# Hybrid layer: attention and gated convolution, output projection, gated feed-forward

A Trainium2 kernel in Tile, and a series of changes to it. Each change is traced through the code, then its result is given.

Weights stream by DMA from the sync queue into six slots of `sw_in`; ScalarE and VectorE split each piece into a high and a low part in `sw_split`, and TensorE forms three matmuls per tile into PSUM. The first phase interleaves pieces of head 0's K and Q products through `steps`; later products take whole pieces of eight tiles through `product`, and most convolution weights and the feed-forward weights go through seven-product block pairs. Work that belongs between matmuls, such as `x_scale`, the norms, `attend`, `sums` and `mix`, is queued with `after` and traced by `tick`, which runs once per row tile of a product. The framework orders accesses to the same bytes as the code traces them, and a pool tile waits for a free slot of its tag at its first write.

## The inputs

The reference program's inputs, by name, type and shape:

~~~text
x: float32 [1, 512, 2048]
meta_tokens: float32 [16, 2048]
g_mix: float32 [1, 2048]
w_in: float32 [1, 2048, 6144]
g_q: float32 [1, 128]
g_k: float32 [1, 128]
conv_w: float32 [1, 3, 1024]
g_attn_out: float32 [1, 1024]
g_conv_out: float32 [1, 1024]
w_out: float32 [1, 2048, 2048]
g_ffn: float32 [1, 2048]
w_gate: float32 [1, 2048, 5632]
w_up: float32 [1, 2048, 5632]
w_down: float32 [1, 5632, 2048]
~~~

## The kernel

This version passes the check below. Parts that the changes do not touch are left out, as marked.

~~~python
import math
from contextlib import ExitStack, nullcontext
import concourse.bass as bass
import concourse.tile as tile
from concourse import mybir
from concourse.masks import make_identity
from concourse._compat import with_exitstack
F32 = mybir.dt.float32
F32R = mybir.dt.float32r
AF = mybir.ActivationFunctionType
ALU = mybir.AluOpType
PSUM = bass.MemoryType.PSUM
P = 128
D = 2048
SEQ = 512
META = 16
L = META + SEQ
HEADS = 8
FF = 5632
KT = D // P
FT = FF // P
CHUNKS = (4, 6, 6, 6)
T2 = SEQ // 2
EPS = 1e-6
Q0 = [0, 112, 240, 368, 496]
@with_exitstack
def hybrid_layer(ctx: ExitStack, tc: tile.TileContext, xT, w_in, w_out, w_gu, w_down, vecs, out):
    nc = tc.nc
    ve, sc, gp, pe = nc.vector, nc.scalar, nc.gpsimd, nc.tensor
    def open_pool(name, bufs=1, **kw):
        return tc.alloc_tile_pool(name=name, bufs=bufs, reuse_waits="tile", **kw)
    keep = ctx.enter_context(tc.tile_pool(name="keep", bufs=1))
# ... lines 33 to 41 left out
    def t512(cols=SEQ, tag="t", bufs=6):
        n_tmp[0] += 1
        return tmp.tile([P, cols], F32, tag=tag, bufs=bufs, name=f"tmp{n_tmp[0]}")
    def small(name):
        return sm.tile([P, 512], F32, tag="sm", name=name)
    vec = keep.tile([P, 75], F32, name="vec")
# ... lines 48 to 50 left out
    g_att, g_cnv = vec[:, 32:40], vec[:, 40:48]
    g_q, g_k = vec[:, 48:49], vec[:, 49:50]
    cw = vec[:, 50:74]
    ones = const.tile([P, P], F32, name="ones")
    ve.memset(ones, 1.0)
    one = const.tile([P, 1], F32, name="one")
    ve.memset(one, 1.0)
    warm = small("warm")
    for i in range(10):
        pe.matmul(warm[:, :P], ones, ones, start=True, stop=True)
    ident = const.tile([P, P], F32, name="ident")
    make_identity(nc, ident)
    later = const.tile([P, P], F32, name="later")
# ... lines 64 to 67 left out
    carry = const.tile([P, P], F32R, name="carry")
    ve.tensor_copy(carry, later)
    ve.tensor_copy(carry[0:1, :], ones[0:1, :])
    ones_r = keep.tile([P, P], F32R, name="ones_r")
    ve.tensor_copy(ones_r, ones)
    later_r = const.tile([P, P], F32R, name="later_r")
    ve.tensor_copy(later_r, later)
    gq_s = const.tile([P, 1], F32, name="gq_s")
    ve.tensor_scalar(gq_s, g_q, 1.0 / math.sqrt(P), None, ALU.mult)
    acc_h = hpool.tile([P, SEQ], F32, name="acc_h")
    hpool.tile([P, 24], F32, name="pad_h")
    sw_in = sw.tile([P, 6 * 8 * P], F32, name="sw_in")
    sw_split = sw.tile([P, 6 * 8 * P], F32R, name="sw_split")
    def w_place(t, n, i):
        return t[:, i * n * P : (i + 1) * n * P]
    FIRST = ((0, 2), (2, 4), (4, 8), (8, 12), (12, 16))
    CB = 2
    OUT_TILES = [k + 8 * half for k in range(8) for half in (1, 0)]
    groups_w = [
        [w_in[c, b] for c in (16, *(c + j for j in range(1, HEADS) for c in (8, 0, 16)), 32, 40, *range(24, 24 + CB)) for b in range(2)],
        [w_out[OUT_TILES[2 * i + t], b] for i in range(KT // 2) for t, b in (((0, 0), (1, 0), (0, 1), (1, 1)) if not i else ((0, 0), (0, 1), (1, 0), (1, 1)))],
    ]
    assert all(len(g) % 4 == 0 for g in groups_w)
    pairs = []
    for j in range(1, HEADS):
        pairs.append((8, [w_in[c + j, b] for b in range(2) for c in (32, 40)]))
        if j >= CB and j % 2:
            pairs.append((8, [w_in[c, b] for b in range(2) for c in (23 + j, 24 + j)]))
    CONV = len(pairs)
    def gate_up(f):
        return 8, [w_gu[n, f, k] for k in range(2) for n in range(2)]
    def two_down(j, n):
        return 2 * n, [
            w_down[4 * j + m : 4 * j + m + 3 : 2, k, :, : n * P].rearrange("t p c -> p t c") for k in range(2) for m in range(2)
        ]
    for f in range(FT):
        pairs.append(gate_up(f))
    k0 = CHUNKS[0]
    for j in range(KT // 4):
        pairs.append(two_down(j, k0))
    for n in CHUNKS[1:]:
        for j in range(KT // 2):
            pairs.append((n, [w_down[2 * j + m, k][:, k0 * P : (k0 + n) * P] for k in range(2) for m in range(2)]))
        k0 += n
    QUADS = ("11", "12", "22", "21")
    SIX = CONV + FT + KT // 4
    pieces = [("first", a, b) for a, b in FIRST for _ in range(2)]
    n_first = len(pieces)
    pieces += [("wide", 0, i) for i in range(len(groups_w[0]))]
    pieces += [("pair", i, s) for i in range(CONV) for s in range(7)]
    pieces += [("wide", 1, i) for i in range(len(groups_w[1]))]
    pieces += [("pair", i, s) for i in range(CONV, len(pairs)) for s in range(7)]
    quads, sums, split_w, used, wide, raws = {}, {}, [], [0], {}, []
    S_AHEAD = 2
    READ_FIRST = (*range(CONV + 9, CONV + 13), *range(CONV + FT, SIX))
    latest, opened, cast, put_off = [None], [None], [None], []
    def load_first(i):
        _, a, b = pieces[i]
        at = w_place(sw_in, 8, 2 + (i + 1) % 2 * 2 + a // 8)
        raws.append(at[:, a % 8 * P : (a % 8 + b - a) * P])
        src = w_in[i % 2 * -8 + 8, a // 8][:, a % 8 * P : (a % 8 + b - a) * P]
        tc.keep_in_program_order(nc.sync.dma_start(raws[i], src))
    def quad_place(i, q):
        m = QUADS.index(q)
        return w_place(sw_in, pairs[i][0], m if i < SIX else (4 * (i - SIX) + m) % 6)
    def load_quad(i, q):
        if i < len(pairs):
            n, srcs = pairs[i]
            quads[i, q] = quad_place(i, q)
            src, dst = srcs[("11", "12", "21", "22").index(q)], quads[i, q]
            if len(src.shape) == 3:
                dst = dst.rearrange("p (t c) -> p t c", t=2)
            nc.sync.dma_start(dst, src)
    def load_wide(g, i):
        if i < len(groups_w[g]):
            wide[g, i] = w_place(sw_in, 8, i % 4)
            return nc.sync.dma_start(wide[g, i], groups_w[g][i])
        load_quad((0, CONV)[g], QUADS[i % 4])
    def load_next(i, q):
        m = QUADS.index(q)
        if i == CONV - 1:
            load_wide(1, m)
        elif i < SIX:
            load_quad(i + 1, q)
            if i + 1 == SIX and m == 3:
                load_quad(SIX + 1, QUADS[0])
        else:
            load_quad(i + 1 + (m + 2) // 4, QUADS[(m + 2) % 4])
    def split_quad(src, n, half=None, later=False):
        if half is None:
            at = (len(split_w) + 1) % (S_AHEAD + 1) * 16 * P
            hi, lo = (sw_split[:, at + i * n * P : at + (i + 1) * n * P] for i in range(2))
        else:
            at = half * 8 * P
            hi, lo = (sw_split[:, at + i * 4 * P : at + (i * 4 + n) * P] for i in range(2))
        cast[0] = sc.copy(hi, src)
        def low():
            latest[0] = ve.tensor_tensor(lo, src, hi.bitcast(F32), ALU.subtract)
        if not later:
            low()
        split_w.append((hi, lo))
        return low
    def add_quads(i, name, a, b):
        n = pairs[i][0]
        sums[name] = w_place(sw_in, n, (4 if n == 8 else 6) + ((name == "t3") ^ i % 2))
        return ve.tensor_tensor(sums[name], a, b, ALU.add)
    def add_t3(i, b):
        t3 = add_quads(i, "t3", b["12"], b["22"])
        if i == CONV + 1:
            tc.keep_in_program_order(t3)
        load_next(i, "12")
    def add_last(i, b):
        ve.tensor_tensor(sums["t2"], sums["t2"], b["21"], ALU.add)
        load_next(i, "21")
    FIRST_ORDER = (5, 0, 1, 2, 3, 4, 6)
    def read_first(i):
        return tc.issue_after(opened[0].ins) if i in READ_FIRST else nullcontext()
    def prepare():
        kind, i, s = pieces[len(split_w)]
        with tc.high_priority():
            if kind == "first":
                at = len(split_w)
                split_quad(raws[at], s - i, at % 6)
                if at + 1 == n_first:
                    for i in (2, 3):
                        tc.keep_in_program_order(load_wide(0, i))
                return
            if kind == "wide":
                split_quad(wide[i, s], 8)
                load_wide(i, s + 4)
                return
            n, swapped = pairs[i][0], i in (0, CONV)
# ... lines 200 to 202 left out
            if s == 0:
                if i - 1 in (0, CONV):
                    low = split_quad(b["11"], n, later=True)
                    def rest():
                        low()
                        if i - 1 == CONV:
                            add_quads(i, "t1", b["11"], b["12"])
                        load_next(i, "11")
                    put_off.append(rest)
                    if i - 1 != CONV:
                        add_quads(i, "t1", b["11"], b["12"])
                    return
                with read_first(i - 1):
                    split_quad(b["11"], n)
                    add_quads(i, "t1", b["11"], b["12"])
                load_next(i, "11")
            elif s == 1:
                with read_first(i - 1):
                    split_quad(sums["t1"], n)
                    sums["t2"] = sums["t1"]
                    latest[0] = ve.tensor_tensor(sums["t2"], sums["t2"], b["22"], ALU.add)
                    if not swapped:
                        add_t3(i, b)
            elif s == 2:
                split_quad(sums["t2"], n)
                if swapped:
                    with tc.issue_after(latest[0].ins):
                        add_t3(i, b)
            elif s == 3:
# ... lines 232 to 259 left out
    waiting = []
    def after(k_tiles, work):
        waiting.append([k_tiles, work])
    def tick():
        for w in waiting:
            w[0] -= 1
        while any(w[0] <= 0 for w in waiting):
            w = next(w for w in waiting if w[0] <= 0)
            waiting.remove(w)
            w[1]()
    def product_steps(parts, acts, n):
        k, last = 0, n - 1
        while k <= last:
            hi, lo = next_w()
            ws = [(hi[:, a : a + P], lo[:, a : a + P]) for a in range(0, hi.shape[-1], P)]
            for n_part, (ps, a, b) in enumerate(parts):
                for i, (wh, wl) in enumerate(ws):
                    ah, al = acts[k + i]
                    pe.matmul(ps, wh, ah[:, a:b], start=k + i == 0, stop=False)
                    for w, x in ((wl, ah), (wh, al)) if used[0] <= n_first else ((wh, al), (wl, ah)):
                        pe.matmul(ps, w, x[:, a:b], start=False, stop=k + i == last and x is (al if used[0] <= n_first else ah))
                    if (n_part * len(ws) + i + 1) % len(parts) == 0:
                        tick()
            k += len(ws)
            yield
    def product(parts, acts):
        for _ in product_steps(parts, acts, len(acts)):
            pass
    def split(hi, lo, src, eng=ve):
        return sc.copy(hi, src), eng.tensor_tensor(lo, src, hi.bitcast(F32), ALU.subtract)
    def rsqrt(dst, v, n, y=None, t=None, eng=ve, times=None):
        y = t512(n, "r", 3) if y is None else y
        t = t512(n, "r", 3) if t is None else t
        sc.activation(y[:, :n], v, AF.Ln)
        sc.activation(y[:, :n], y[:, :n], AF.Exp, scale=-0.5)
        last = sc.activation(t[:, :n], y[:, :n], AF.Square)
        if times is not None:
            eng.tensor_tensor(y[:, :n], y[:, :n], times, ALU.mult)
        eng.scalar_tensor_tensor(t[:, :n], t[:, :n], -0.5, v, ALU.mult, ALU.mult)
        eng.scalar_tensor_tensor(dst, t[:, :n], 1.5, y[:, :n], ALU.add, ALU.mult)
        return last
    def square_sum(acc, src, first, s=None, eng=gp):
        if first:
            sc.activation(acc, src, AF.Square)
        else:
            s = t512(src.shape[-1], "r", 3)[:, : src.shape[-1]] if s is None else s
            sc.activation(s, src, AF.Square)
            eng.tensor_tensor(acc, acc, s, ALU.add)
    dram = ctx.enter_context(tc.tile_pool(name="dram", bufs=1, space=bass.MemoryType.DRAM))
    accp = open_pool("accp")
    xpool = open_pool("xpool", KT, side="right")
    H = L // 2
    n_tiles = [npool.tile([P, 2, L + 48], F32R, name=f"n{k}")[:, :, 40:] for k in range(KT)]
    n_parts = [[t[:, part] for part in range(2)] for t in n_tiles]
    npool.tile([P, 52], F32, name="pad_n")
    n_hl = []
    accs = [rpool.tile([P, L], F32, name=f"acc_x{i}") for i in range(2)]
    acc = accs[0]
    ms, r, eps_r2, r2 = accs[1], rpool.tile([P, L], F32, name="r"), accs[1], acc
    def x_scale():
        ve.tensor_tensor(acc, acc, accs[1], ALU.add)
        for a in (0, H):
            ps = small(f"ssx{a}")
            pe.matmul(ps[:, :H], ones, acc[:, a : a + H], start=True, stop=True)
            ve.tensor_scalar(ms[:, a : a + H], ps[:, :H], 1.0 / D, EPS, ALU.mult, ALU.add)
        rsqrt(r, ms, L)
        gp.tensor_scalar(eps_r2, ms, EPS, 0.0, ALU.mult, ALU.add)
        gp.tensor_tensor(r2, r, r, ALU.mult)
    xts = []
    def load_x(k):
        xts.append(xpool.tile([P, L], F32, tag="xt", name=f"xt{k}"))
        nc.sync.dma_start(xts[k], xT[k])
    def split_x(k):
        nh, nl = (t[:, :L] for t in n_parts[k])
        g = g_mix[:, k : k + 1]
        sc.activation(nh, xts[k], AF.Copy, scale=g)
        ve.scalar_tensor_tensor(nl, xts[k], g, nh.bitcast(F32), ALU.mult, ALU.subtract)
        n_hl.append((nh, nl))
    def square_x(k):
        if k < 2:
            sc.activation(accs[k], xts[k], AF.Square)
        else:
            s = t512(L, "r", 3)
            sc.activation(s, xts[k], AF.Square)
            ve.tensor_tensor(accs[k % 2], accs[k % 2], s, ALU.add)
    def flat(ps):
        return ps.rearrange("p a b -> p (a b)")[:, T2 : T2 + L]
    def parts_of_all(ps):
        return [(ps[:, 0, T2:], 0, T2), (ps[:, 1, : L - T2], T2, L)]
    def two(t):
        return t.rearrange("p (a b) -> p a b", a=2)
    def read_qk(ps, g, cols):
        raw = t512(L, "e", 2)[:, :cols]
        s = t512(L, "e2", 2)[:, :cols]
        sc.activation(s, ps, AF.Square)
        last = sc.activation(raw, ps, AF.Copy, scale=g)
        return raw, s, cols, last
    pk0 = pp.tile([P, 2, 512], F32, tag="pp", name="pk0")
    pq0 = pp.tile([P, 2, 512], F32, tag="pp", name="pq0")
    steps = [
        product_steps(parts_of_all(pk0), n_hl, KT),
        product_steps([(pq0[:, 0, :], META, L)], n_hl, KT),
    ]
    for a, b in FIRST:
        for i in range(2):
            load_first(len(raws))
            if a == i == 0:
                load_x(0)
        for k in range(max(a, 1), b):
            load_x(k)
    with tc.high_priority(1 << 20):
        for i in range(2):
            tc.keep_in_program_order(load_wide(0, i))
    for a, b in FIRST:
        for k in range(a, b):
            split_x(k)
        for step in steps:
            next(step)
    read_k0, read_q0 = read_qk(flat(pk0), g_k, L), read_qk(pq0[:, 0, :], gq_s, SEQ)
    for k in range(6):
        square_x(k)
    with tc.issue_after(read_k0[3].ins):
        for k in range(6, KT):
            square_x(k)
    after(16, x_scale)
    xpool.release()
    apool = open_pool("apool", side="right")
    kns = [apool.tile([P, 640], F32, name=f"kn{i}") for i in range(1)]
    for t in kns:
        gp.memset(t[:, L:640], 0.0)
    apool.tile([P, 1344], F32, tag="sp", name="first_sp")
    accp.tile([P, 48], F32, name="pad_acc")
    acc_c = accp.tile([P, SEQ], F32, name="acc_c")
    acc_a = accp.tile([P, SEQ], F32, name="acc_a")
    N = T2 + 2
    C0 = META - 2
    mpool = open_pool("mpool")
    def host(m, name):
        return mpool.tile([P, 8 * N + (48 if m == 0 else 0)], F32R, tag=f"m{m}", name=name)
    hosts = [host(m, f"host{m}") for m in range(2)]
    lent = {}
    for t, row in zip(hosts, ((("kh", 384), ("kl", 384), ("sh", L), ("sl", L)), (("qh", SEQ), ("ql", SEQ), ("bh", 288), ("bl", 288)))):
        at = 0
        for tag, n in row:
            lent[tag] = t[:, at : at + n]
            at += n
    stpool = open_pool("stpool")
    mix_dram = [dram.tile([P, 4, 4, 2 * N], F32R, name=f"mix_dram{m}") for m in range(2)]
    MIX_AT = (1, 2, 0, 3)
    xpool2 = open_pool("xpool2")
    oa_dram = [dram.tile([P, 2, SEQ], F32R, name=f"oa_dram{h}") for h in range(HEADS)]
    def stage(name):
        return stpool.tile([P, 4 * N], F32R, tag="st_o", bufs=2, name=name)
    xs = {}
    def load_mix(k):
        xs[k] = xpool2.tile([P, 4, N], F32, tag="x", name=f"x_mix{k}")
        for m in range(4):
            at = C0 + m % 2 * T2
            tc.keep_in_program_order(nc.sync.dma_start(xs[k][:, m], xT[k + m // 2 * 8][:, at : at + N]))
    def mix_x(k):
        x = xs[k]
        for i in range(2):
            sc.activation(x[:, 2 * i : 2 * i + 2], x[:, 2 * i : 2 * i + 2], AF.Copy, scale=g_mix[:, k + 8 * i : k + 8 * i + 1])
        a0, a1, b0, b1 = (x[:, m] for m in range(4))
        ve.tensor_tensor(b1, b1, a1, ALU.subtract)
        ve.tensor_tensor(a1, a0, a1, ALU.subtract)
        ve.scalar_tensor_tensor(a0, b1, -1.0, a0, ALU.mult, ALU.subtract)
        ve.scalar_tensor_tensor(b0, a0, -1.0, b0, ALU.mult, ALU.subtract)
        for m in (2, 0):
            st = stage(f"st_x{k}_{m}").rearrange("p (a b n) -> p a b n", a=2, b=2)
            split(st[:, :, 0], st[:, :, 1], x[:, m : m + 2])
            gp.dma_start(mix_dram[k // 4][:, 2 - m : 4 - m, k % 4], st.rearrange("p a b n -> p a (b n)"))
    def qk_norm(read, dst, parts_of, name, at=("sh", "sl")):
        raw, s, cols = read[:3]
        sh, sl = (lent[t][:, :cols] for t in at)
        dst = raw if dst is None else dst
        cuts = [(0, cols)] if cols == SEQ else [(0, T2), (T2, L)]
        split(sh, sl, s)
        def finish():
            v = t512(L, "v", 2)[:, :cols]
            for a, b in cuts:
                q = small(f"ss_{name}{a}")[:, : b - a]
                pe.matmul(q, ones_r, sh[:, a:b], start=True, stop=False)
                pe.matmul(q, ones_r, sl[:, a:b], start=False, stop=True)
                ve.scalar_tensor_tensor(
                    v[:, a:b], q, 1.0 / P, eps_r2[:, L - cols + a : L - cols + b], ALU.mult, ALU.add
                )
            rsqrt(dst, v, cols, times=raw)
            hi, lo, n = parts_of
            split(hi, lo, dst[:, :n])
        return finish
    selected = [None]
    SEG = [(0, 512), (512, 912), (912, 1344)]
    def head(h):
        if h:
            pk = pp.tile([P, 2, 512], F32, tag="pp", name=f"pk{h}")
            product(parts_of_all(pk), n_hl)
        read = read_qk(flat(pk), g_k, L) if h else read_k0
        kn = kns[0]
        kh, kl = lent["kh"], lent["kl"]
        after(8 if h else 19, qk_norm(read, kn[:, :L], (kh, kl, 384), f"k{h}"))
        if h:
            load_mix(h - 1)
            pq = pp.tile([P, 2, 512], F32, tag="pp", name=f"pq{h}")
            product([(pq[:, 0, :], META, L)], n_hl)
        read = read_qk(pq[:, 0, :], gq_s, SEQ) if h else read_q0
        qn, qh, ql = read[0], lent["qh"], lent["ql"]
        after(9 if h else 22, qk_norm(read, None, (qh, ql, SEQ), f"q{h}", ("sh", "sl") if h else ("qh", "ql")))
        pv = pp.tile([P, 2, 512], F32, tag="pp", name=f"pv{h}")
        product(parts_of_all(pv), n_hl)
        vt = t512(L, "e", 2)
        with tc.high_priority(0 if h else 1 << 20):
            ve.tensor_tensor(vt[:, :L], flat(pv), r, ALU.mult)
        after(6 if h else 15, lambda: attend(h, kn, kh, kl, qn, qh, ql, vt))
    def attend(h, kn, kh, kl, qn, qh, ql, vt):
        ta, tb = small(f"va{h}"), small(f"vb{h}")
        for b in range(4):
            pe.transpose(ta[:, b * P : (b + 1) * P], vt[:, b * P : (b + 1) * P], ident)
        pe.transpose(tb[:16, :P], vt[:, 512:L], ident)
        vh = apool.tile([P, 384], F32R, tag="vh", name=f"vh{h}")
        vl = apool.tile([P, 384], F32R, tag="vl", name=f"vl{h}")
        v32 = apool.tile([P, 256], F32, tag="v32", name=f"v32{h}")
# ... lines 482 to 485 left out
        for b in (2, 1, 0):
            zs[b] = z = small(f"z{h}_{b}")
            kk, q0 = slice(b * P, (b + 1) * P), Q0[b]
            n = SEQ - q0
            pe.matmul(z[:, :n], kh[:, kk], qh[:, q0:], start=True, stop=False)
            pe.matmul(z[:, :n], kh[:, kk], ql[:, q0:], start=False, stop=False)
            pe.matmul(z[:, :n], kl[:, kk], qh[:, q0:], start=False, stop=True)
            if b == 2:
                pe.matmul(z[:, 272:416], kn[:, 384:512], qn[:, 368:], start=True, stop=True)
                pe.matmul(z[:, 416:432], kn[:, 512:640], qn[:, 496:], start=True, stop=True)
        lw = apool.tile([P, 1344], F32, tag="lw", name=f"lw{h}")
        sp = apool.tile([P, 1344], F32, tag="sp", name=f"sp{h}")
        lb = apool.tile([P, 1344], F32, tag="lb", name=f"lb{h}")
        def causal(t, s):
            regions = {0: [(0, 112, 16)], 1: [(0, P, 0)], 2: [(0, P, 0), (272, 400, 0), (416, 432, 0)]}
            for a, b, base in regions[s]:
                v = t[:, SEG[s][0] + a : SEG[s][0] + b]
                selected[0] = gp.affine_select(
                    out=v, in_=v, pattern=[[1, b - a]], compare_op=ALU.is_gt, fill=0.0,
                    base=base, channel_multiplier=-1,
                )
        hl, ws = [None] * 3, [None] * 3
        for s in (2, 1, 0):
            a, b = SEG[s]
# ... lines 510 to 516 left out
            th = apool.tile([P, b - a], F32R, tag=f"th{s}", name=f"sph{h}_{s}")
            tl = apool.tile([P, b - a], F32R, tag=f"tl{s}", name=f"spl{h}_{s}")
# ... lines 519 to 530 left out
        def sums(s):
            a, b = SEG[s]
            th, tl = hl[s]
            c = small(f"c{h}_{s}")
            if s == 2:
                pe.matmul(c[:, :432], later_r, th, start=True, stop=False)
                pe.matmul(c[:, :432], later_r, tl, start=False, stop=False)
                pe.matmul(c[:, P:416], ones_r, bh, start=False, stop=False)
                pe.matmul(c[:, P:416], ones_r, bl, start=False, stop=True)
            else:
                pe.matmul(c[:, : b - a], carry, th, start=True, stop=False)
                pe.matmul(c[:, : b - a], carry, tl, start=False, stop=True)
            if s:
                n, (a0, b0) = SEQ - Q0[s], SEG[s - 1]
                th, tl = hl[s - 1]
                ve.tensor_tensor(lw[0:1, b0 - n : b0], c[0:1, :n], sp[0:1, a : a + n], ALU.add)
                split(th[0:1, :], tl[0:1, :], lw[0:1, a0:b0])
                after(6, lambda: sums(s - 1))
            ve.tensor_tensor(lb[:, a:b], lb[:, a:b], c[:, : b - a], ALU.subtract)
            sc.activation(lw[:, a:b], lb[:, a:b], AF.Exp)
            causal(lw, s)
            n = (512, 400, 272)[s]
            th = apool.tile([P, b - a], F32R, tag=f"th{s}", name=f"wh{h}_{s}")
            tl = apool.tile([P, b - a], F32R, tag=f"tl{s}", name=f"wl{h}_{s}")
            split(th[:, :n], tl[:, :n], lw[:, a : a + n])
            ws[s] = (th[:, :n], tl[:, :n])
            if s == 0:
                after(11, lambda: mix(ws))
        def mix(ws):
            o = small(f"o{h}")
            for b in range(3):
                kk, q0 = slice(b * P, (b + 1) * P), Q0[b]
# ... lines 563 to 569 left out
            st = stage(f"st_o{h}")[:, : 2 * SEQ].rearrange("p (a b) -> p a b", a=2)
            hi = sc.activation(st[:, 0], o, AF.Copy, scale=g)
            lo = ve.scalar_tensor_tensor(st[:, 1], o, g, st[:, 0].bitcast(F32), ALU.mult, ALU.subtract)
            square_sum(acc_a, o, h == 0, eng=ve)
            gp.dma_start(oa_dram[h], st)
            if h < HEADS - 1:
                with tc.issue_after(hi.ins), tc.issue_after(lo.ins):
                    mix_x(h)
        after(14, lambda: sums(2))
    for h in range(HEADS):
        head(h)
    def token_scale(acc, dst, count, name, work, eng=ve, in_order=False, later=False):
        sh, sl = work[:2]
        with tc.high_priority(1 << 20 if in_order else 0):
            split(sh, sl, acc, eng)
            ps = small(f"ss_{name}")
            first_sum = pe.matmul(ps, ones_r, sh, start=True, stop=False)
            if in_order:
                tc.keep_in_program_order(first_sum)
            pe.matmul(ps, ones_r, sl, start=False, stop=True)
        def rest(v, y, t):
            ve.tensor_scalar(v, ps, 1.0 / count, EPS, ALU.mult, ALU.add)
            return rsqrt(dst, v, SEQ, y, t, eng)
        return rest if later else rest(*work[2:])
    def cu_product(name):
        ps = pp.tile([P, 2, 512], F32, tag="pp", name=name)
        product([(ps[:, t, :N], C0 + t * T2, C0 + t * T2 + N) for t in range(2)], n_hl)
        return ps
    def conv3(y, cu, j):
        sc.activation(y, cu[:, :SEQ], AF.Copy, scale=cw[:, 3 * j : 3 * j + 1])
        for t in (1, 2):
            ve.scalar_tensor_tensor(y, cu[:, t : t + SEQ], cw[:, 3 * j + t : 3 * j + t + 1], y, ALU.mult, ALU.add)
    def gated(p, j, y, gb, s):
        ve.tensor_tensor(p, y, gb, ALU.mult)
        square_sum(acc_c, p, j == 0, s, ve)
        sc.activation(p, p, AF.Copy, scale=g_cnv[:, j : j + 1])
    load_mix(7)
    after(19, lambda: mix_x(7))
    pc = cu_product("pc0")
    cu0 = t512(L, "e", 2)[:, : SEQ + 2]
    ve.tensor_tensor(cu0[:, :T2], pc[:, 0, :T2], r2[:, C0 : C0 + T2], ALU.mult)
    ve.tensor_tensor(cu0[:, T2:], pc[:, 1, :N], r2[:, C0 + T2 :], ALU.mult)
    pu = cu_product("pu0")
    ve.tensor_tensor(cu0[:, :T2], pu[:, 0, :T2], cu0[:, :T2], ALU.mult)
    ve.tensor_tensor(cu0[:, T2:], pu[:, 1, :N], cu0[:, T2:], ALU.mult)
    y0 = t512(L, "e2", 2)[:, :SEQ]
    conv3(y0, cu0, 0)
    pb = pp.tile([P, 2, 512], F32, tag="pp", name="pb0")
    product([(pb[:, 0, :], META, L)], n_hl)
    gb0 = t512(L, "v", 2)[:, :SEQ]
    ve.tensor_tensor(gb0, pb[:, 0, :], r[:, META:], ALU.mult)
    assert not waiting
    def mixed_view(t):
        return t[:, : 8 * N].rearrange("p (k a n) -> p k a n", k=4, a=2)
    def load_mixed(t, i, m):
        with tc.high_priority(1 << 20):
            return gp.dma_start(t.rearrange("p k a n -> p k (a n)"), mix_dram[m][:, MIX_AT[i]])
    mixed = [[mixed_view(host(m, f"mixed1_{m}")) for m in range(2)]]
    with tc.issue_after(selected[0].ins):
        for m in range(2):
            load_mixed(mixed[0][m], 0, m)
# ... lines 631 to 634 left out
    ocpool.tile([P, 48], F32, name="pad_oc")
    def oc_slot(i, dt, name):
        return ocpool.tile([P, SEQ], dt, tag=f"oc{i}", name=name)
    OC_ORDER = (0, 1, 2, 3, 4, 5, 7, 6)
    ocf = {0: oc_slot(0, F32, "p0")}
    gated(ocf[0], 0, y0, gb0, t512(L, "r", 3)[:, :SEQ])
    tmp.release()
    const.release()
    mixp = open_pool("mixp")
    mixed += [[mixp.tile([P, 4, 2, N], F32R, name=f"mixed{i}_{m}") for m in range(2)] for i in (2, 3)]
    for i in (1, 2):
        for m in range(2):
            load = load_mixed(mixed[i][m], i, m)
            if i > 1 or m:
                tc.keep_in_program_order(load)
    ctmp = open_pool("ctmp", side="right")
    def raw_block(kh, th, a=0, n=N):
        at = C0 + th * T2 + a
        return lambda part, k: n_parts[k + 8 * kh][part][:, at : at + n]
    def mixed_block(t, a=0, n=N):
        return lambda part, k: t[k // 4][:, k % 4, part, a : a + n]
    def last_block(a=0, n=N):
        return lambda part, k: n_parts[k][part][:, C0 + N + a : C0 + N + a + n]
    def conv_acts(a=0, n=N):
        return [
            raw_block(0, 0, a, n),
            *(mixed_block(t, a, n) for t in mixed),
            last_block(a, n),
            raw_block(1, 0, a, n),
            raw_block(1, 1, a, n),
        ]
    CN = SEQ + 2
    gb1 = oc_slot(7, F32, "gb1")
    pb = pp.tile([P, 2, 512], F32, tag="pp", name="pb1")
    product([(pb[:, 0, :], META, L)], n_hl)
    ve.tensor_tensor(gb1, pb[:, 0, :], r[:, META:], ALU.mult)
    sm.release()
    pp.release()
    xyz = open_pool("xyz", 2, space=PSUM)
    sm = open_pool("sm2", 1, space=PSUM)
    for k in range(8):
        tc.keep_in_program_order(gp.dma_start(n_tiles[k][:, :, C0 + N : C0 + 2 * N], mix_dram[k // 4][:, MIX_AT[3], k % 4].rearrange("p (a n) -> p a n", a=2)))
    sides_c = ctmp.tile([P, 3, N], F32, name="sides_c")
    def wide_product(parts, acts):
        hi, lo = next_w()
        for ps, a, b in parts:
            for n, (k, ah, al) in enumerate(acts):
                kk = slice(k * P, (k + 1) * P)
                pe.matmul(ps, hi[:, kk], ah[:, a:b], start=n == 0, stop=False)
                pe.matmul(ps, hi[:, kk], al[:, a:b], start=False, stop=False)
                pe.matmul(ps, lo[:, kk], ah[:, a:b], start=False, stop=n == 7)
                if b == SEQ:
                    tick()
    def block_product(ps, act, start):
        hi, lo = next_w()
        i = pieces[used[0] - 1][1]
        m = max(1, ps.shape[-1] // T2)
        cols = ps.shape[-1] // m
        n = pairs[i][0] // m
        for j in range(m):
            p, skip = ps[:, j * cols : (j + 1) * cols], m > 1 or not start
            for k in range(n):
                kk = slice((j * n + k) * P, (j * n + k + 1) * P)
                ah, al = act(0, k), act(1, k)
                opening = pe.matmul(p, hi[:, kk], ah, start=start and j == k == 0, stop=False, skip_group_check=skip)
                if j == k == 0:
                    tc.keep_in_program_order(opening)
                pe.matmul(p, hi[:, kk], al, start=False, stop=False, skip_group_check=skip)
                pe.matmul(p, lo[:, kk], ah, start=False, stop=k == n - 1, skip_group_check=skip)
    between = []
    def go_between():
        if between:
            with tc.high_priority(), tc.issue_after(latest[0].ins):
                between.pop(0)()
    def pair_product(acts, cols, out2, side, fifth=None, hook=None):
        i = pieces[used[0]][1]
        def bank(name):
            return xyz.tile([P, 512], F32, tag=name, name=f"{name}{i}")[:, :cols]
        def read_out(dst, src):
            with tc.high_priority(1 << 20 if i in (CONV, CONV + 1) else 0):
                sc.copy(dst, src)
        y, z, x = bank("y"), bank("z"), bank("x")
        p1, p5, u2 = side
        first = i in (0, CONV)
        if first:
            block_product(y, acts[5], True)
            go_between()
# ... lines 722 to 739 left out
        while put_off:
            with tc.high_priority(), tc.issue_after(opened[0].ins):
                put_off.pop()()
        if fifth:
            fifth()
        if not first:
            block_product(y, acts[5], True)
        return y, lambda: (block_product(x, acts[6], False), x)[1]
    def conv_pair(j, fifth=None):
        u = ctmp.tile([P, CN], F32, tag="cu", bufs=2, name=f"cu{j}")
# ... lines 750 to 756 left out
        ocf[j] = ctmp.tile([P, SEQ], F32, tag="work0", name="y6") if j == 6 else oc_slot(min(j, 6), F32, f"y{j}")
        conv3(ocf[j], u, j)
    def gate_pair(j):
        b1 = ctmp.tile([P, CN], F32, tag="cu", bufs=2, name=f"b{j}")[:, :SEQ]
        b0 = ctmp.tile([P, CN], F32, name=f"b{j - 1}", tag="b0")[:, :SEQ]
# ... lines 762 to 771 left out
    def scale_a():
        w = [ctmp.tile([P, SEQ], F32R, tag=f"work{i}", name=f"acc_{i}") for i in (1, 2)]
        waiting_a.append(token_scale(acc_a, acc_a, 1024, "a", w, ve, True, True))
    def scale_a_rest():
        waiting_a.pop()(*(ctmp.tile([P, SEQ], F32, tag=f"work{i}", name=f"work_a{i}") for i in range(3)))
# ... lines 777 to 790 left out
    oa_last = oapool.tile([P, 4, 2, SEQ], F32R, name="oa_last")
# ... lines 792 to 794 left out
    oc_hi = oapool.tile([P, HEADS, SEQ], F32R, name="oc_hi")
# ... lines 796 to 806 left out
    def slots(pool, dt, m, n, name, **kw):
        c = 2 * m * n * T2
        t = pool.tile([P, c + 64], dt, name=name, **kw)
        t = t[:, 4 : 4 + c].rearrange("p (s a k t) -> p s a k t", s=m, a=2, k=n)
        return [t[:, s] for s in range(m)]
    def slot(pool, dt, n, tag, name):
        return slots(pool, dt, 1, n, name, tag=tag)[0]
    def pad(pool, n):
        pool.tile([P, n // 4], F32, name=f"pad_{pool.name}")
# ... lines 816 to 819 left out
    fx = {i: dram.tile([P, 2, 8, T2], F32R, name=f"fx{i}") for i in (4, 6)}
    def wide_tmp(tag, dt=F32, bufs=1):
        n_tmp[0] += 1
        return hbuf.tile([P, SEQ], dt, tag=tag, bufs=bufs, name=f"w{n_tmp[0]}")
    def scale_c():
        w = (wide_tmp("st", F32R, 2), wide_tmp("st", F32R, 2), t2, wide_tmp("h", bufs=2), t1)
        token_scale(acc_c, acc_c, 1024, "c", w)
    t1, t2 = (w_place(sw_in, 8, 5)[:, n * SEQ : (n + 1) * SEQ] for n in range(2))
    def load_f(s, n):
        for part in range(2):
            gp.dma_start(acts[s][:, part, :n], fx[s][:, part, :n], max_dma_last_dim=4096)
    ps_out = []
    def out_tile():
        i = len(ps_out)
        ps_out.append([[(xyz.tile([P, 512], F32, tag=t, name=f"po{i}{t}"), 0, SEQ)] for t in ("x", "z")])
        if i == KT - 1:
            z, y = ps_out[i][1][0][0], xyz.tile([P, 512], F32, tag="y", name=f"po{i}y")
            ps_out[i][1] = [(y[:, T2:], T2, SEQ), (z[:, :T2], 0, T2)]
# ... lines 838 to 843 left out
    for i, j in enumerate(OUT_TILES):
# ... lines 845 to 850 left out
        if i == KT - 2:
# ... lines 852 to 856 left out
            sides = fp.tile([P, 3 * T2], F32, name="sides")
# ... lines 858 to 861 left out
            def new_places(i):
                p, m = groups[i]
                for n, t in enumerate(slots(rings_p[p], F32R, m, 6, f"ring{i}", tag=f"ring{i}")):
                    ring[i + n] = t
            def ring_place():
                n_ring[0] += 1
                return ring[(n_ring[0] - 1) % 12]
# ... lines 869 to 876 left out
        if half == 1:
            src = hbuf.tile([P, 6, T2], F32, tag="src", name=f"src{k}")
        def residual(eng):
            ve.tensor_tensor(t1, ps[0][0][0], acc_a, ALU.mult)
            eng.tensor_tensor(hj, hj, t1, ALU.add)
            for o, a, b in ps[1]:
                ve.tensor_tensor(t2[:, a:b], o, acc_c[:, a:b], ALU.mult)
                eng.tensor_tensor(hj[:, a:b], hj[:, a:b], t2[:, a:b], ALU.add)
                blks = src[:, 2 * half + a // T2 : 2 * half + b // T2]
                sc.activation(blks, hj[:, a:b].rearrange("p (a t) -> p a t", t=T2), AF.Copy, scale=g_ffn[:, j : j + 1])
                if a:
                    late_block()
        def split_f(s, i):
            split(acts[s][:, 0, k], acts[s][:, 1, k], src[:, i])
        def late_block():
            ve.tensor_tensor(src[:, 4], src[:, 3], src[:, 1], ALU.subtract)
            split_f(1, 4)
        def third_block():
            ve.scalar_tensor_tensor(src[:, 4], src[:, 4], -1.0, src[:, 0], ALU.mult, ALU.subtract)
            split_f(2, 4)
        def fourth_block():
            ve.scalar_tensor_tensor(src[:, 5], src[:, 4], -1.0, src[:, 2], ALU.mult, ALU.subtract)
            if i < KT - 1:
                ve.tensor_tensor(src[:, 1], src[:, 0], src[:, 1], ALU.subtract)
            split_f(3, 5)
        def fifth_block():
            ve.tensor_tensor(src[:, 1], src[:, 0], src[:, 1], ALU.subtract)
            split_f(4, 1)
            square_sum(acc_h, hj, False, wide_tmp("h", bufs=2), ve)
            hbuf.release()
            nonlocal apool
            apool = open_pool("apool")
# ... lines 909 to 930 left out
        (gp if i < KT - 1 else nc.sync).dma_start(out[j], hj)
    assert not waiting
    acts = [acts[s] for s in range(7)]
    def ffn_pair(acts, c1, c2, fifth=None, hook=None):
        cols = c1.shape[-1]
        side = [sides[:, n * T2 : n * T2 + cols] if cols == T2 or not n else c2[:, 2 - n] for n in range(3)]
        views = [lambda part, k, t=t: t[:, part, k] for t in acts]
        y, last = pair_product(views, cols, [c2[:, t] for t in range(2)], side, fifth, hook)
        ve.tensor_tensor(c1[:, 0], y, side[0], ALU.add)
        return last()
    gu_pool = open_pool("gu_pool", 2)
    def h_scale():
        w = apool.tile([P, 5, SEQ], F32R, tag="s5", name="work_r")
        a, b = apool.tile([P, 2, SEQ], F32, tag="odd", name="work_a"), apool.tile([P, SEQ], F32, tag="even", name="work_b")
        rest = token_scale(acc_h, acc_h, D, "h", (w[:, 0], w[:, 1]), ve, True, True)
        waiting_h.append(lambda: rest(a[:, 0], a[:, 1], b))
    waiting_h = []
    def h_scale_rest():
        with tc.issue_after(opened[0].ins):
            last = waiting_h.pop()()
        with tc.issue_after(last.ins):
            sc.preload_act_table_set("silu_and_others")
    r_h = two(acc_h)
    fd = [[dram.tile([P, 2, n, T2], F32R, name=f"fd{c}_{s}") for s in range(7)] for c, n in enumerate(CHUNKS)]
    at = [(c, k) for c, n in enumerate(CHUNKS) for k in range(n)]
    def store_acts(blks, n, slots, kp):
        t = apool.tile([P, 2, n, T2], F32R, tag=f"s{n}", name=f"s{kp}_{n}")
        split(t[:, 0], t[:, 1], blks)
        c, k = at[kp]
        for i, s in enumerate(slots):
            if kp < FT // 2 - 1:
                gp.dma_start(fd[c][s][:, :, k], t[:, :, i])
            else:
                nc.sync.dma_start(fd[c][s][:, :, k].bitcast(F32), t[:, :, i].bitcast(F32))
    even = [None]
    open_gates = []
    AT_ONCE = 3 * CHUNKS[0]
    def gate(f, g1, u1):
# ... lines 969 to 972 left out
        if f % 2 == 0:
            even[0] = even_f = apool.tile([P, 3, T2], F32, tag="even", name=f"even{f}")
# ... lines 975 to 977 left out
        else:
            even_f = even[0]
            odd = apool.tile([P, 5, T2], F32, tag="odd", name=f"odd{f}")
# ... lines 981 to 996 left out
    for f in range(FT):
        g1 = gu_pool.tile([P, 2, T2], F32, tag="c1", name=f"g{f}")
        u1 = gu_pool.tile([P, 2, T2], F32, tag="c2", name=f"u{f}")
        def hook(n):
            if n == max(AT_ONCE - f, 1) and open_gates:
                with tc.issue_after(latest[0].ins):
                    gate(*open_gates.pop(0))
# ... lines 1004 to 1019 left out
    d_first = first.tile([P, 4, SEQ], F32, name="d_first")
# ... lines 1021 to 1026 left out
    d = cpool.tile([P, 4, SEQ], F32, name="d")
# ... lines 1028 to 1030 left out
    def add_down(j, c):
        gp.dma_start(two(out[j]), c, accum_op=ALU.add)
    def part(c, n):
        return c[:, :, n * T2 : (n + 1) * T2]
# ... lines 1035 to 1090 left out
def kernel(**inputs):
# ... lines 1092 to 1094 left out
    def a(name):
        return np.asarray(inputs[name])
    def tiles(w, rows):
        k, n = w.shape
        t = w.reshape(k // rows, rows // P, P, n // P, P).transpose(3, 0, 2, 1, 4)
        return np.ascontiguousarray(t).reshape(n // P, k // rows, P, rows)
    def cols(v):
        return v.reshape(-1, P).T
# ... lines 1103 to 1127 left out
    args = [nc.dram_tensor(n, v.shape, mybir.dt.from_np(v.dtype), kind="ExternalInput").ap() for n, v in arrays.items()]
    out = nc.dram_tensor("out_T", (KT, P, SEQ), F32, kind="ExternalOutput").ap()
# ... lines 1130 to 1135 left out
~~~

## The check

Each version is built for the chip and then run in the instruction-level simulator with its race detector on. The run must end, and the outputs must be finite and agree with the reference within bounds. A version can fail by a data race (a PSUM bank conflict among them), a semaphore race, a deadlock, NaN or inf, wrong values, a read of memory that it has not written, or a refusal by the build. The simulator fills memory that was never written with NaN and refuses most reads of bytes that still belong to an earlier tile. Tile gives a tile its slot at its first write; tiles of one tag take their slots in the order in which the code first writes them, while other ready work may be reordered; a deadlock over slots is found when the kernel is built.

## Change 1, to the kernel above

~~~diff
--- before.py
+++ after.py
@@ -84,10 +84,9 @@
     CB = 2
     OUT_TILES = [k + 8 * half for k in range(8) for half in (1, 0)]
     groups_w = [
-        [w_in[c, b] for c in (16, *(c + j for j in range(1, HEADS) for c in (8, 0, 16)), 32, 40, *range(24, 24 + CB)) for b in range(2)],
+        [w_in[c, b] for c in (*(c + j for j in range(1, HEADS) for c in (8, 0, 16)), 32, 40, *range(24, 24 + CB)) for b in range(2)],
         [w_out[OUT_TILES[2 * i + t], b] for i in range(KT // 2) for t, b in (((0, 0), (1, 0), (0, 1), (1, 1)) if not i else ((0, 0), (0, 1), (1, 0), (1, 1)))],
     ]
-    assert all(len(g) % 4 == 0 for g in groups_w)
     pairs = []
     for j in range(1, HEADS):
         pairs.append((8, [w_in[c + j, b] for b in range(2) for c in (32, 40)]))
@@ -111,7 +110,7 @@
         k0 += n
     QUADS = ("11", "12", "22", "21")
     SIX = CONV + FT + KT // 4
-    pieces = [("first", a, b) for a, b in FIRST for _ in range(2)]
+    pieces = [("first", a, b) for a, b in FIRST for _ in range(3)]
     n_first = len(pieces)
     pieces += [("wide", 0, i) for i in range(len(groups_w[0]))]
     pieces += [("pair", i, s) for i in range(CONV) for s in range(7)]
@@ -123,9 +122,9 @@
     latest, opened, cast, put_off = [None], [None], [None], []
     def load_first(i):
         _, a, b = pieces[i]
-        at = w_place(sw_in, 8, 2 + (i + 1) % 2 * 2 + a // 8)
+        at = w_place(sw_in, 8, 4 - i % 3 * 2 + a // 8)
         raws.append(at[:, a % 8 * P : (a % 8 + b - a) * P])
-        src = w_in[i % 2 * -8 + 8, a // 8][:, a % 8 * P : (a % 8 + b - a) * P]
+        src = w_in[(8, 0, 16)[i % 3], a // 8][:, a % 8 * P : (a % 8 + b - a) * P]
         tc.keep_in_program_order(nc.sync.dma_start(raws[i], src))
     def quad_place(i, q):
         m = QUADS.index(q)
@@ -155,7 +154,7 @@
             load_quad(i + 1 + (m + 2) // 4, QUADS[(m + 2) % 4])
     def split_quad(src, n, half=None, later=False):
         if half is None:
-            at = (len(split_w) + 1) % (S_AHEAD + 1) * 16 * P
+            at = (len(split_w) + 2) % (S_AHEAD + 1) * 16 * P
             hi, lo = (sw_split[:, at + i * n * P : at + (i + 1) * n * P] for i in range(2))
         else:
             at = half * 8 * P
@@ -188,9 +187,9 @@
             if kind == "first":
                 at = len(split_w)
                 split_quad(raws[at], s - i, at % 6)
-                if at + 1 == n_first:
-                    for i in (2, 3):
-                        tc.keep_in_program_order(load_wide(0, i))
+                if at % 3 == 2 and s in (8, KT):
+                    for n in (s // 8 - 1, s // 8 + 1):
+                        tc.keep_in_program_order(load_wide(0, n))
                 return
             if kind == "wide":
                 split_quad(wide[i, s], 8)
@@ -355,13 +354,15 @@
         last = sc.activation(raw, ps, AF.Copy, scale=g)
         return raw, s, cols, last
     pk0 = pp.tile([P, 2, 512], F32, tag="pp", name="pk0")
-    pq0 = pp.tile([P, 2, 512], F32, tag="pp", name="pq0")
+    pq0 = small("pq0")
+    pv0 = pp.tile([P, 2, 512], F32, tag="pp", name="pv0")
     steps = [
         product_steps(parts_of_all(pk0), n_hl, KT),
-        product_steps([(pq0[:, 0, :], META, L)], n_hl, KT),
+        product_steps([(pq0, META, L)], n_hl, KT),
+        product_steps(parts_of_all(pv0), n_hl, KT),
     ]
     for a, b in FIRST:
-        for i in range(2):
+        for i in range(3):
             load_first(len(raws))
             if a == i == 0:
                 load_x(0)
@@ -375,13 +376,13 @@
             split_x(k)
         for step in steps:
             next(step)
-    read_k0, read_q0 = read_qk(flat(pk0), g_k, L), read_qk(pq0[:, 0, :], gq_s, SEQ)
+    read_k0, read_q0 = read_qk(flat(pk0), g_k, L), read_qk(pq0, gq_s, SEQ)
     for k in range(6):
         square_x(k)
     with tc.issue_after(read_k0[3].ins):
         for k in range(6, KT):
             square_x(k)
-    after(16, x_scale)
+    after(1, x_scale)
     xpool.release()
     apool = open_pool("apool", side="right")
     kns = [apool.tile([P, 640], F32, name=f"kn{i}") for i in range(1)]
@@ -457,20 +458,28 @@
         read = read_qk(flat(pk), g_k, L) if h else read_k0
         kn = kns[0]
         kh, kl = lent["kh"], lent["kl"]
-        after(8 if h else 19, qk_norm(read, kn[:, :L], (kh, kl, 384), f"k{h}"))
+        after(8 if h else 4, qk_norm(read, kn[:, :L], (kh, kl, 384), f"k{h}"))
         if h:
             load_mix(h - 1)
             pq = pp.tile([P, 2, 512], F32, tag="pp", name=f"pq{h}")
             product([(pq[:, 0, :], META, L)], n_hl)
         read = read_qk(pq[:, 0, :], gq_s, SEQ) if h else read_q0
         qn, qh, ql = read[0], lent["qh"], lent["ql"]
-        after(9 if h else 22, qk_norm(read, None, (qh, ql, SEQ), f"q{h}", ("sh", "sl") if h else ("qh", "ql")))
-        pv = pp.tile([P, 2, 512], F32, tag="pp", name=f"pv{h}")
-        product(parts_of_all(pv), n_hl)
-        vt = t512(L, "e", 2)
-        with tc.high_priority(0 if h else 1 << 20):
-            ve.tensor_tensor(vt[:, :L], flat(pv), r, ALU.mult)
-        after(6 if h else 15, lambda: attend(h, kn, kh, kl, qn, qh, ql, vt))
+        after(9 if h else 7, qk_norm(read, None, (qh, ql, SEQ), f"q{h}", ("sh", "sl") if h else ("qh", "ql")))
+        pv = pv0
+        if h:
+            pv = pp.tile([P, 2, 512], F32, tag="pp", name=f"pv{h}")
+            product(parts_of_all(pv), n_hl)
+        vts = []
+        def scale_v():
+            vts.append(t512(L, "e", 2))
+            with tc.high_priority(0 if h else 1 << 20):
+                ve.tensor_tensor(vts[0][:, :L], flat(pv), r, ALU.mult)
+        if h:
+            scale_v()
+        else:
+            after(5, scale_v)
+        after(6 if h else 15, lambda: attend(h, kn, kh, kl, qn, qh, ql, vts[0]))
     def attend(h, kn, kh, kl, qn, qh, ql, vt):
         ta, tb = small(f"va{h}"), small(f"vb{h}")
         for b in range(4):
~~~

The first phase computes V beside K and Q for head 0, with `w_in` column 16 moved from the wide pieces to `load_first`, new wide loads in `prepare`, and re-timed callbacks. Two things are to be checked: whether slots 0 and 1 of `sw_in` keep V's pieces until `split_quad` reads them, and whether `x_scale` writes `r` before `scale_v` reads it.

`load_first` puts V's pieces (i % 3 == 2) at `w_place(sw_in, 8, 4 - i % 3 * 2 + a // 8)`: slot 0 for pieces 2, 5 and 8, slot 1 for pieces 11 and 14. After all fifteen loads the code still traces `tc.keep_in_program_order(load_wide(0, i))` for i = 0 and 1. `load_wide` writes slot i % 4, and `groups_w[0]` now begins with c + j = 9, so slot 0 is filled with `w_in[9, 0]` and slot 1 with `w_in[9, 1]`.

No `split_quad` has been traced at that point, because the first `next(step)` stands in the loop below. The order on these bytes is V load, wide load, split. It is enforced, so nothing races, but all sixteen row tiles of `pv0` use column 9, a K column of head 1, in place of column 16.

`head(0)` now runs no product, so the queued callbacks count their ticks from `pk1`. `x_scale` runs at tick 1 and `scale_v` at tick 5, so `r` is written first. Head 0's V is wrong all the same, and its attention output with it.

Verdict: it gives wrong values.

Result: the version gave wrong values.

~~~text
output 0 (1, 512, 2048): relative error 4.589e-01 (under 2e-2 is asked for); farthest at (0, 332, 851): -39.094871520996094 for -88.98551940917969
~~~

## Change 2, to the kernel above

~~~diff
--- before.py
+++ after.py
@@ -123,9 +123,9 @@
     latest, opened, cast, put_off = [None], [None], [None], []
     def load_first(i):
         _, a, b = pieces[i]
-        at = w_place(sw_in, 8, 2 + (i + 1) % 2 * 2 + a // 8)
+        at = w_place(sw_in, 8, 4 - i % 3 * 2 + a // 8)
         raws.append(at[:, a % 8 * P : (a % 8 + b - a) * P])
-        src = w_in[i % 2 * -8 + 8, a // 8][:, a % 8 * P : (a % 8 + b - a) * P]
+        src = w_in[(8, 0, 16)[i % 3], a // 8][:, a % 8 * P : (a % 8 + b - a) * P]
         tc.keep_in_program_order(nc.sync.dma_start(raws[i], src))
     def quad_place(i, q):
         m = QUADS.index(q)
~~~

The change makes `load_first` cycle through three places of `sw_in` and three `w_in` columns, where it alternated between two, and leaves `pieces` and `steps` alone. Two things are to be checked: whether each piece holds the columns of the product, `pk0` or `pq0`, that takes it, and whether pieces in slots 0 and 1 of `sw_in` survive `load_wide` until `split_quad` reads them.

`pieces` still holds two entries per range of `FIRST`, ten in all, and `for step in steps:` takes them in turn: even pieces go to `pk0`, odd pieces to `pq0`. The source is now `w_in[(8, 0, 16)[i % 3], a // 8]`. Pieces 0, 2, 4, 6, 8 therefore hold columns 8, 16, 0, 8, 16, and pieces 1, 3, 5, 7, 9 hold columns 0, 8, 16, 0, 8. `pk0` needs column 8 throughout and gets it only in pieces 0 and 6; `pq0` needs column 0 and gets it only in pieces 1 and 7. Each product sums row tiles of three different columns.

Slot 0 takes pieces 2 and 5, slot 1 takes piece 8, and `load_wide(0, 0)` and `load_wide(0, 1)` overwrite both slots before any split is traced. `groups_w[0]` begins with `w_in[16, 0]` and `w_in[16, 1]`, and those three pieces are column 16 at the same row-tile offsets, so the overwrite puts back equal bytes. The mixed columns alone make head 0's K and Q wrong.

Verdict: it gives wrong values.

Result: the version gave wrong values.

~~~text
output 0 (1, 512, 2048): relative error 3.544e-01 (under 2e-2 is asked for); farthest at (0, 244, 1778): -5.949687480926514 for -50.4646110534668
~~~

## Change 3, to the kernel above

~~~diff
--- before.py
+++ after.py
@@ -575,7 +575,7 @@
             if h < HEADS - 1:
                 with tc.issue_after(hi.ins), tc.issue_after(lo.ins):
                     mix_x(h)
-        after(14, lambda: sums(2))
+        after(14 if h else 9, lambda: sums(2))
     for h in range(HEADS):
         head(h)
     def token_scale(acc, dst, count, name, work, eng=ve, in_order=False, later=False):
@@ -614,10 +614,10 @@
     ve.tensor_tensor(cu0[:, T2:], pu[:, 1, :N], cu0[:, T2:], ALU.mult)
     y0 = t512(L, "e2", 2)[:, :SEQ]
     conv3(y0, cu0, 0)
-    pb = pp.tile([P, 2, 512], F32, tag="pp", name="pb0")
-    product([(pb[:, 0, :], META, L)], n_hl)
+    pb = small("pb0")
+    product([(pb, META, L)], n_hl)
     gb0 = t512(L, "v", 2)[:, :SEQ]
-    ve.tensor_tensor(gb0, pb[:, 0, :], r[:, META:], ALU.mult)
+    ve.tensor_tensor(gb0, pb, r[:, META:], ALU.mult)
     assert not waiting
     def mixed_view(t):
         return t[:, : 8 * N].rearrange("p (k a n) -> p k a n", k=4, a=2)
@@ -701,7 +701,7 @@
                     tc.keep_in_program_order(opening)
                 pe.matmul(p, hi[:, kk], al, start=False, stop=False, skip_group_check=skip)
                 pe.matmul(p, lo[:, kk], ah, start=False, stop=k == n - 1, skip_group_check=skip)
-    between = []
+    between, side_read = [], [None]
     def go_between():
         if between:
             with tc.high_priority(), tc.issue_after(latest[0].ins):
@@ -712,7 +712,7 @@
             return xyz.tile([P, 512], F32, tag=name, name=f"{name}{i}")[:, :cols]
         def read_out(dst, src):
             with tc.high_priority(1 << 20 if i in (CONV, CONV + 1) else 0):
-                sc.copy(dst, src)
+                side_read[0] = sc.copy(dst, src)
         y, z, x = bank("y"), bank("z"), bank("x")
         p1, p5, u2 = side
         first = i in (0, CONV)
~~~

Head 0's `sums(2)` runs after 9 ticks where it ran after 14, `pb0` moves from the `pp` pool to `small`, and `read_out` records its copy in `side_read`. Two things are to be checked: whether `mix(0)`, now earlier, still follows `load_mix(0)` when it calls `mix_x(0)`, and whether the `sm` tiles of head 7 get slots while `pb0` accumulates.

A product calls `tick()` once per row tile, 16 times. Counted from the start of `head(1)`, `attend(0)` runs at tick 15, `sums(2)` at 24, `sums(1)` at 30, `sums(0)` at 36 and, through `after(11, lambda: mix(ws))`, `mix(0)` at 47. `load_mix(h - 1)` follows `pk1`, at tick 16, so `xs[0]` exists when `mix_x(0)` reads it. `attend(1)` comes at 48 + 6 = 54, still after `mix(0)`, and `load_mix(1)` at 64.

From the end of `head(7)`, `attend(7)` runs at tick 6, `sums(2)` at 20, `sums(1)` at 26, `sums(0)` at 32 and `mix(7)` at 43; `pc0`, `pu0` and `pb0` cover ticks 1-16, 17-32 and 33-48. Every `c` tile is thus written, and its readers traced, before `pb0`. Only `o7` falls inside. `pb0` needs weights, `n_hl`, `r` and a `v` slot, none of them from `mix(7)`, so no wait can close. By the Trainium skill's "PSUM — Partial Sum Buffer", a starting matmul clears bits in its own 2 KiB bank only, and each tile has its own.

Verdict: it passes the check.

Result: the version passed the check.

## Change 4, to the kernel above

This one passes the check and is taken as given; a later change starts from it.

~~~diff
--- before.py
+++ after.py
@@ -155,7 +155,7 @@
             load_quad(i + 1 + (m + 2) // 4, QUADS[(m + 2) % 4])
     def split_quad(src, n, half=None, later=False):
         if half is None:
-            at = (len(split_w) + 1) % (S_AHEAD + 1) * 16 * P
+            at = (len(split_w) + 2) % (S_AHEAD + 1) * 16 * P
             hi, lo = (sw_split[:, at + i * n * P : at + (i + 1) * n * P] for i in range(2))
         else:
             at = half * 8 * P
~~~

## Change 5, on top of change 4

~~~diff
--- before.py
+++ after.py
@@ -84,10 +84,9 @@
     CB = 2
     OUT_TILES = [k + 8 * half for k in range(8) for half in (1, 0)]
     groups_w = [
-        [w_in[c, b] for c in (16, *(c + j for j in range(1, HEADS) for c in (8, 0, 16)), 32, 40, *range(24, 24 + CB)) for b in range(2)],
+        [w_in[c, b] for c in (*(c + j for j in range(1, HEADS) for c in (8, 0, 16)), 32, 40, *range(24, 24 + CB)) for b in range(2)],
         [w_out[OUT_TILES[2 * i + t], b] for i in range(KT // 2) for t, b in (((0, 0), (1, 0), (0, 1), (1, 1)) if not i else ((0, 0), (0, 1), (1, 0), (1, 1)))],
     ]
-    assert all(len(g) % 4 == 0 for g in groups_w)
     pairs = []
     for j in range(1, HEADS):
         pairs.append((8, [w_in[c + j, b] for b in range(2) for c in (32, 40)]))
@@ -111,7 +110,7 @@
         k0 += n
     QUADS = ("11", "12", "22", "21")
     SIX = CONV + FT + KT // 4
-    pieces = [("first", a, b) for a, b in FIRST for _ in range(2)]
+    pieces = [("first", a, b) for a, b in FIRST for _ in range(3)]
     n_first = len(pieces)
     pieces += [("wide", 0, i) for i in range(len(groups_w[0]))]
     pieces += [("pair", i, s) for i in range(CONV) for s in range(7)]
@@ -123,9 +122,9 @@
     latest, opened, cast, put_off = [None], [None], [None], []
     def load_first(i):
         _, a, b = pieces[i]
-        at = w_place(sw_in, 8, 2 + (i + 1) % 2 * 2 + a // 8)
+        at = w_place(sw_in, 8, 4 - i % 3 * 2 + a // 8)
         raws.append(at[:, a % 8 * P : (a % 8 + b - a) * P])
-        src = w_in[i % 2 * -8 + 8, a // 8][:, a % 8 * P : (a % 8 + b - a) * P]
+        src = w_in[(8, 0, 16)[i % 3], a // 8][:, a % 8 * P : (a % 8 + b - a) * P]
         tc.keep_in_program_order(nc.sync.dma_start(raws[i], src))
     def quad_place(i, q):
         m = QUADS.index(q)
@@ -188,9 +187,9 @@
             if kind == "first":
                 at = len(split_w)
                 split_quad(raws[at], s - i, at % 6)
-                if at + 1 == n_first:
-                    for i in (2, 3):
-                        tc.keep_in_program_order(load_wide(0, i))
+                if at % 3 == 2 and s in (8, KT):
+                    for n in (s // 8 - 1, s // 8 + 1):
+                        tc.keep_in_program_order(load_wide(0, n))
                 return
             if kind == "wide":
                 split_quad(wide[i, s], 8)
@@ -355,33 +354,32 @@
         last = sc.activation(raw, ps, AF.Copy, scale=g)
         return raw, s, cols, last
     pk0 = pp.tile([P, 2, 512], F32, tag="pp", name="pk0")
-    pq0 = pp.tile([P, 2, 512], F32, tag="pp", name="pq0")
+    pq0 = small("pq0")
+    pv0 = pp.tile([P, 2, 512], F32, tag="pp", name="pv0")
     steps = [
         product_steps(parts_of_all(pk0), n_hl, KT),
-        product_steps([(pq0[:, 0, :], META, L)], n_hl, KT),
+        product_steps([(pq0, META, L)], n_hl, KT),
+        product_steps(parts_of_all(pv0), n_hl, KT),
     ]
     for a, b in FIRST:
-        for i in range(2):
+        for i in range(3):
             load_first(len(raws))
             if a == i == 0:
                 load_x(0)
         for k in range(max(a, 1), b):
             load_x(k)
-    with tc.high_priority(1 << 20):
-        for i in range(2):
-            tc.keep_in_program_order(load_wide(0, i))
     for a, b in FIRST:
         for k in range(a, b):
             split_x(k)
         for step in steps:
             next(step)
-    read_k0, read_q0 = read_qk(flat(pk0), g_k, L), read_qk(pq0[:, 0, :], gq_s, SEQ)
+    read_k0, read_q0 = read_qk(flat(pk0), g_k, L), read_qk(pq0, gq_s, SEQ)
     for k in range(6):
         square_x(k)
     with tc.issue_after(read_k0[3].ins):
         for k in range(6, KT):
             square_x(k)
-    after(16, x_scale)
+    after(1, x_scale)
     xpool.release()
     apool = open_pool("apool", side="right")
     kns = [apool.tile([P, 640], F32, name=f"kn{i}") for i in range(1)]
@@ -457,20 +455,28 @@
         read = read_qk(flat(pk), g_k, L) if h else read_k0
         kn = kns[0]
         kh, kl = lent["kh"], lent["kl"]
-        after(8 if h else 19, qk_norm(read, kn[:, :L], (kh, kl, 384), f"k{h}"))
+        after(8 if h else 4, qk_norm(read, kn[:, :L], (kh, kl, 384), f"k{h}"))
         if h:
             load_mix(h - 1)
             pq = pp.tile([P, 2, 512], F32, tag="pp", name=f"pq{h}")
             product([(pq[:, 0, :], META, L)], n_hl)
         read = read_qk(pq[:, 0, :], gq_s, SEQ) if h else read_q0
         qn, qh, ql = read[0], lent["qh"], lent["ql"]
-        after(9 if h else 22, qk_norm(read, None, (qh, ql, SEQ), f"q{h}", ("sh", "sl") if h else ("qh", "ql")))
-        pv = pp.tile([P, 2, 512], F32, tag="pp", name=f"pv{h}")
-        product(parts_of_all(pv), n_hl)
-        vt = t512(L, "e", 2)
-        with tc.high_priority(0 if h else 1 << 20):
-            ve.tensor_tensor(vt[:, :L], flat(pv), r, ALU.mult)
-        after(6 if h else 15, lambda: attend(h, kn, kh, kl, qn, qh, ql, vt))
+        after(9 if h else 7, qk_norm(read, None, (qh, ql, SEQ), f"q{h}", ("sh", "sl") if h else ("qh", "ql")))
+        pv = pv0
+        if h:
+            pv = pp.tile([P, 2, 512], F32, tag="pp", name=f"pv{h}")
+            product(parts_of_all(pv), n_hl)
+        vts = []
+        def scale_v():
+            vts.append(t512(L, "e", 2))
+            with tc.high_priority(0 if h else 1 << 20):
+                ve.tensor_tensor(vts[0][:, :L], flat(pv), r, ALU.mult)
+        if h:
+            scale_v()
+        else:
+            after(5, scale_v)
+        after(6 if h else 15, lambda: attend(h, kn, kh, kl, qn, qh, ql, vts[0]))
     def attend(h, kn, kh, kl, qn, qh, ql, vt):
         ta, tb = small(f"va{h}"), small(f"vb{h}")
         for b in range(4):
~~~

The first phase now computes V beside K and Q for head 0, its wide loads move into `prepare`, and `x_scale`, the norms and `scale_v` are re-timed. Two things are to be checked: whether `load_wide` refills slots 0 to 3 of `sw_in` only after `split_quad` has read their first pieces, and whether `x_scale` writes `r` and `eps_r2` before head 0's callbacks read them.

`load_first` places K's pieces in slots 4 and 5, Q's in 2 and 3, V's in 0 and 1, the second of each pair for a >= 8. `prepare` splits pieces in index order, and the loads follow `split_quad` when `at % 3 == 2 and s in (8, KT)`. At piece 8 (s = 8), n is 0 and 2: slot 0's pieces 2, 5, 8 and slot 2's pieces 1, 4, 7 have all been split. At piece 14 (s = 16), n is 1 and 3: slot 1's pieces 11, 14 and slot 3's 10, 13 have been split. Each refill is traced after its slot's last reader, and the early `load_wide` block is gone. `groups_w[0]` now has 50 entries, no multiple of 4, but `load_wide` hands i = 50 to 53 to `load_quad` as `QUADS[i % 4]`, so each quad of pair 0 is loaded once, into the slot i % 4 whose wide piece has just been split.

`head(0)` runs no product, so its callbacks count from `pk1`'s first tick. `x_scale` runs at tick 1 and writes `r` and `eps_r2`. K's `finish` reads `eps_r2` at tick 4, `scale_v` reads `r` at 5, and Q's `finish` reads `eps_r2` at 7. K's raw tile has its last reader at tick 4, so `scale_v` finds one of the two `e` slots.

Verdict: it passes the check.

Result: the version passed the check.

## Change 6, on top of change 5

~~~diff
--- before.py
+++ after.py
@@ -467,16 +467,10 @@
         if h:
             pv = pp.tile([P, 2, 512], F32, tag="pp", name=f"pv{h}")
             product(parts_of_all(pv), n_hl)
-        vts = []
-        def scale_v():
-            vts.append(t512(L, "e", 2))
-            with tc.high_priority(0 if h else 1 << 20):
-                ve.tensor_tensor(vts[0][:, :L], flat(pv), r, ALU.mult)
-        if h:
-            scale_v()
-        else:
-            after(5, scale_v)
-        after(6 if h else 15, lambda: attend(h, kn, kh, kl, qn, qh, ql, vts[0]))
+        vt = t512(L, "e", 2)
+        with tc.high_priority(0 if h else 1 << 20):
+            ve.tensor_tensor(vt[:, :L], flat(pv), r, ALU.mult)
+        after(6 if h else 15, lambda: attend(h, kn, kh, kl, qn, qh, ql, vt))
     def attend(h, kn, kh, kl, qn, qh, ql, vt):
         ta, tb = small(f"va{h}"), small(f"vb{h}")
         for b in range(4):
~~~

The change removes `scale_v`, so that every head, head 0 included, multiplies `pv` by `r` into `vt` at once in `head`, with no tick count before it. Two things are to be checked: whether `x_scale` has written `r` before head 0's multiply reads it, and whether `vt` can get a slot of tag `e` while `read_k0` and `read_q0` hold theirs.

`after(1, x_scale)` needs a tick, and `head(0)` runs no product, so `ve.tensor_tensor(vt[:, :L], flat(pv), r, ALU.mult)` is traced while `r` is unwritten. That is a fault of its own, a read of unwritten memory, but a run would be needed to meet it. At build time it means that `x_scale`'s later write of `r` must wait for this multiply.

Tag `e` has 2 slots, held by the raw tiles of `read_k0` and `read_q0`; `vt` is the third. K's raw is last read by `eng.tensor_tensor(y[:, :n], y[:, :n], times, ALU.mult)` in the `rsqrt` that `finish` calls; this instruction overwrites `y` and so waits for the Square that reads `y` into `t`. That `t` needs a slot of tag `r`, which has 3: two hold `x_scale`'s `y` and `t`, one holds K's `y`. `x_scale`'s pair is freed only by the instruction that writes `r`, which waits for the multiply, which waits for `vt`. Q's `finish` queues behind K's `t` in tag `r`, so the other `e` slot stays held and the circle is closed.

Verdict: it deadlocks.

Result: the version deadlocked.

~~~text
DeadlockException: Deadlock detected!
Tile tmp19_594 (needed by I-595, InstTensorTensor from kernel.py::472) is waiting for a slot of tag 'e' of pool 'tmp' (bufs=2); all of that tag's slots are held by tmp1_507, tmp3_511.
Tile pq1_834 (needed by I-838, InstMatmult from kernel.py::277) is waiting for a slot of tag 'pp' of pool 'pp' (bufs=2); all of that tag's slots are held by pk1_596, pv0_150.
Tile tmp24_653 (needed by I-656, InstActivation from kernel.py::294) is waiting for a slot of tag 'r' of pool 'tmp' (bufs=3); all of that tag's slots are held by tmp20_616, tmp21_617, tmp23_652.
If the tiles on a line above must be live at the same time, raise bufs= for their tag or give some of them another tag.
  line 1130, in kernel: with tile.TileContext(nc) as tc:
~~~

## Change 7, on top of change 5

~~~diff
--- before.py
+++ after.py
@@ -379,7 +379,7 @@
     with tc.issue_after(read_k0[3].ins):
         for k in range(6, KT):
             square_x(k)
-    after(1, x_scale)
+    after(16, x_scale)
     xpool.release()
     apool = open_pool("apool", side="right")
     kns = [apool.tile([P, 640], F32, name=f"kn{i}") for i in range(1)]
~~~

The change makes `x_scale` wait 16 ticks where it waited one, and leaves the tick counts of head 0's other callbacks as they are. Two things are to be checked: whether `r` is written before head 0's `scale_v` reads it, and whether `eps_r2`, which shares `accs[1]` with the square sums, holds its final value when the `finish` callbacks of `qk_norm` read it.

`head(0)` runs no product, because K, Q and V were formed in the first phase, so every callback it queues counts from the first tick of `pk1`, as `x_scale` does. `after(5, scale_v)` fires at tick 5 and traces `ve.tensor_tensor(vts[0][:, :L], flat(pv), r, ALU.mult)`. The only printed write of `r` is `rsqrt(r, ms, L)` in `x_scale`, now at tick 16, the last row tile of `pk1`. The multiply reads a tile that nothing has written, and the later write is ordered behind that read.

`eps_r2` is `accs[1]`. K's `finish` reads it at tick 4 and Q's at tick 7, when it still holds the sums left by `square_x` for odd k; `gp.tensor_scalar(eps_r2, ms, EPS, 0.0, ALU.mult, ALU.add)` comes only at tick 16. This is a second fault, but those bytes are written, so it would show only as wrong values when outputs are compared. The unwritten read of `r` stops the run before that. On a chip V would be scaled by leftover bytes.

Verdict: it reads memory that it has not written, or goes out of bounds.

Result: the version read memory that it had not written, or went out of bounds.

~~~text
RuntimeError: Attempt to read data for sbuf tensor r_147 (id: 36) accessed memory that's uninitialized
~~~
